# A change to a kernel

A Trainium2 kernel in raw Bass. Each change is traced through the code before it is run; then its result is given, and at the end why.

## The inputs

From the reference program:

~~~python
D_MODEL = 2048
BATCH = 1
SEQ = 256
DEPTH = 1
N_MIXERS = 3
D_FF = 4 * D_MODEL
D_PLE = 256
NORM_EPS = 1e-6
LN_EPS = 1e-5
NEG = -1e30
NSA_HEADS = 16
NSA_KV_HEADS = 4
NSA_HPG = NSA_HEADS // NSA_KV_HEADS
NSA_HEAD_DIM = D_MODEL // NSA_HEADS
NSA_CMP_LEN = 32
NSA_CMP_STRIDE = 16
NSA_CMP_HIDDEN = NSA_HEAD_DIM
NSA_SEL_LEN = 64
NSA_SEL_TOPK = 16
NSA_SEL_LOCAL = 2
NSA_WINDOW = 512
NSA_Q_BLOCK = 32
NSA_FORCE = 1e9
NSA_IN_WIDTH = NSA_HEADS * NSA_HEAD_DIM + 6 * NSA_KV_HEADS * NSA_HEAD_DIM + 3 * NSA_HEADS
CONV_WIDTH = 31
CONV_INNER = D_MODEL
GLA_HEADS = 4
GLA_DK = D_MODEL // 2 // GLA_HEADS
GLA_DV = D_MODEL // GLA_HEADS
GLA_GATE_RANK = 16
GLA_GATE_NORM = 16.0
GLA_CHUNK = 64
GLA_IN_WIDTH = 2 * GLA_HEADS * GLA_DK + 2 * GLA_HEADS * GLA_DV + GLA_GATE_RANK
N_MIXERS_2 = 4
HEAD_DIM = 64
N_HEADS = D_MODEL // HEAD_DIM
N_KV_HEADS = N_HEADS // 4
GQA_GROUP = N_HEADS // N_KV_HEADS
WINDOW = 128
Q_BLOCK = 128
DIFF_HEADS = D_MODEL // (2 * HEAD_DIM)
def setup_inputs(seed=0):
    out = dict(first_inputs(seed))
    for name, value in second_inputs(seed + 1).items():
        if name != "x":
            out[name + "_2"] = value
    return out
def setup_inputs(seed=0):
    import zlib
    import numpy as np
    out = dict(_drawn_inputs(seed))
    spreads = {}
    factors = {'norm_mix': 6.166,
     'norm_ffn': 9.225,
     'norm_ple': 200.0,
     'nsa_cmp_pos_k': 22.749,
     'nsa_cmp_pos_v': 35.265,
     'swa_sinks_2': 3.333,
     'p': 8.0,
     'ple_w_proj': 8.0,
     'ple_w_gate': 8.0}
    for name, (base, spread) in spreads.items():
        noise = np.random.default_rng([zlib.crc32(name.encode()), seed]).standard_normal(out[name].shape)
        drawn = base * np.exp(spread * noise) if base else spread * noise
        out[name] = __import__('jax').numpy.asarray(drawn.astype(out[name].dtype))
    for name, factor in factors.items():
        out[name] = (out[name] * factor).astype(out[name].dtype)
    return out
~~~

## The kernel

This version passes the check below. Parts that the changes do not touch are left out, as marked.

~~~python
from contextlib import ExitStack
import numpy as np
P = 128
S = 256
D = 2048
DT = D // P
QT = S // P
EPS = 1e-6
NEG = -1e30
HEADS, KVG, HPG = 16, 4, 4
CL, CS = 32, 16
NCMP = (S - CL) // CS + 1
NPAD = 32
# ... lines 14 to 16 left out
CH = 16
# ... lines 18 to 29 left out
WIDE = 4 * P
# ... lines 31 to 46 left out
PB, UB, ZB = {}, {}, {}
# ... lines 48 to 51 left out
    PB[_name], UB[_name], ZB[_name] = _p, _u, _z
# ... lines 53 to 70 left out
PO, NPAR = columns([("g_mix", DT), ("g_ffn", DT), ("g_ple", DT), ("g_fin", DT), ("g0", DT), ("g1", DT), ("g2", DT),
# ... lines 72 to 122 left out
def program(nc, xT, pT, wstream, consts, setup, params, grows, xrows, out):
# ... lines 124 to 130 left out
    with ExitStack() as ctx:
# ... lines 132 to 139 left out
        A = sb("A", [P, DT, 2, S], FR)
        H = sb("H", [P, CH, 2, S], FR)
# ... lines 142 to 185 left out
        xN = x[:, :, :].rearrange("p a b -> p (a b)").rearrange("p (t d) -> p t d", t=QT)
# ... lines 187 to 209 left out
        def gain(name, t):
            return par[:, ds(PO[name][0] + t, 1)]
# ... lines 212 to 219 left out
        z_ready = sem("z_ready")
        z_used = sem("z_used")
# ... lines 222 to 247 left out
        in_xr, wo_sq, wo_turned, wo_hi, a1_ready = (sem(n) for n in ("in_xr", "wo_sq", "wo_turned", "wo_hi", "a1_ready"))
# ... lines 249 to 251 left out
        fd_sq, fd_turned, fd_hi, a2_ready = (sem(n) for n in ("fd_sq", "fd_turned", "fd_hi", "a2_ready"))
# ... lines 253 to 276 left out
        def nsa_product(t, e0, e):
            i, cols = (e - e0) // 2, with_cmp(t, e0, e) + (t + 1) * P
# ... lines 279 to 302 left out
        def _(sp):
            g1 = PO["g_mix"][1]
            sp.dma_start(raw[:, 0, 0:WIDE], wstream[0, :, 0:WIDE]).then_inc(half_landed, 16)
            sp.dma_start(raw[:, 0, WIDE:], wstream[0, :, WIDE:]).then_inc(raw_landed[0], 16)
# ... lines 307 to 322 left out
            for t in range(QT):
                for f in range(4):
                    sp.wait_ge(fin_out, 4 * t + f + 1)
                    w = slice(f * WIDE, f * WIDE + WIDE)
                    sp.dma_start(out[:, t, w], xN[:, t, w]).then_inc(out_done, 16)
            sp.wait_ge(out_done, 16 * 4 * QT)
        @block.tensor
        def _(pe):
            pe.sem_inc(piece_used, SLOTS)
            def units(p, p0, u, u0, n, K, moving, ready=None, between={}, narrow=False, banks=4, mixed=0, free=None, begin=0, halved=(), **first):
                blocks = order(n, K, mixed, **first)
                for q in range(begin, len(blocks) // BLK):
# ... lines 335 to 341 left out
                    def arrive(j, k):
# ... lines 343 to 346 left out
                        if ready and j == 0:
                            pe.wait_ge(*ready(k))
                    def cols(i):
# ... lines 350 to 391 left out
            def rows_group(p, p0, u, u0, K, src, ready=None, between={}, upper=False):
                for t in range(QT):
                    if not upper:
                        pe.wait_ge(z_ready, u + t + 1)
                for k in range(K):
                    if ready:
                        pe.wait_ge(*ready(k))
                    if k % 2 == 0:
                        pe.wait_ge(lo_ready, p + (k // 2 + 1))
                    s, w = (p0 + k // 2) % SLOTS, slice(k % 2 * WIDE, k % 2 * WIDE + WIDE)
                    for t in range(QT):
                        tok = slice(t * P, t * P + P)
                        bank = psum[(u0 + t) % 4 + (4 if upper else 0)]
                        nc.tensor.matmul(bank[:, :], src[:, k, 0, tok], whi[:, s, w], start=(k == 0), stop=False)
                        nc.tensor.matmul(bank[:, :], src[:, k, 0, tok], wlo[:, s, w], start=False, stop=False)
                        last = nc.tensor.matmul(bank[:, :], src[:, k, 1, tok], whi[:, s, w], start=False, stop=(k == K - 1))
                    if k % 2 == 1:
                        last.then_inc(piece_used, 1)
                        if k // 2 in between:
                            between[k // 2]()
            def turn_rows(f, lo_done, turned):
                if f:
                    pe.wait_ge(lo_done, 4 * f)
                for d in range(4):
# ... lines 416 to 418 left out
                    last.then_inc(turned, 1)
# ... lines 420 to 434 left out
            def natural(p, u, src, between={}, pitch=1, ready=None, banks=None):
                for k in range(DT):
# ... lines 437 to 441 left out
                    if ready:
                        pe.wait_ge(*ready(k))
# ... lines 444 to 457 left out
            def nsa_scores(n):
# ... lines 459 to 462 left out
                pe.wait_ge(z_used, 4 + ZB["q"] + 4 * g + (2 if n % 3 == 0 else 4))
# ... lines 464 to 473 left out
            def nsa_turn(n):
                _, t, _, _, probs = nsa_block(n)
                pe.wait_ge(nsa["scaled"], n + 1)
                for b in range(2):
# ... lines 478 to 482 left out
                    last.then_inc(nsa["turned"], 1)
# ... lines 484 to 511 left out
            def cmp_turn(g):
                pe.wait_ge(cp_ready, g + 1)
                for t in range(QT):
# ... lines 515 to 517 left out
                    last.then_inc(nsa["turned"], 1)
# ... lines 519 to 567 left out
            natural(PB["cv"] + 1, UB["cv"] + 2, A, {2 * i: lambda i=i: compress(i) for i in range(2 * CL // BLK)}, pitch=2)
# ... lines 569 to 577 left out
            for k in range(DT):
                w = slice(k * 3 * HEADS, (k + 1) * 3 * HEADS)
                if k:
                    nc.tensor.matmul(bank[:, 0:S], wlo[:, s, w], A[:, k, 0, :], start=False, stop=False)
                last = nc.tensor.matmul(bank, whi[:, s, w], A[:, k, :, :], start=(k == 0), stop=(k == DT - 1))
                if not k:
                    nc.tensor.matmul(bank[:, 0:S], wlo[:, s, w], A[:, k, 0, :], start=False, stop=False)
            last.then_inc(gate_sum, 1)
            wk, wv = slice(DT * 3 * HEADS, DT * 3 * HEADS + P), slice(DT * 3 * HEADS + P, DT * 3 * HEADS + 2 * P)
# ... lines 587 to 600 left out
            def turn_gates():
                pe.wait_ge(z_used, 4 + ZB["misc"] + 1)
# ... lines 603 to 607 left out
            units(PB["q"], PB["q"], UB["q"], UB["q"], 16, DT, lambda j, k: A[:, k, :, :], banks=2,
                  between={q: lambda q=q: nsa_after(q) if q else turn_gates() for q in range(32)})
            def turn_wo(f):
                pe.wait_ge(z_ready, 4 + UB["wo"] + 2 * f + 2)
                turn_rows(f, a1_ready, wo_turned)
            def wo_piece(i, f, h):
                p = PB["wo"] + i
                pe.wait_ge(lo_ready, p + 1)
                for k in range(2 * h, 2 * h + 2):
                    w = slice(k % 2 * WIDE, k % 2 * WIDE + WIDE)
                    for t in range(QT):
                        tok = slice(t * P, t * P + P)
                        bank = psum[(UB["wo"] + 2 * f + t) % 4]
                        nc.tensor.matmul(bank[:, :], H[:, k, 0, tok], whi[:, p % SLOTS, w], start=(k == 0), stop=False)
                        nc.tensor.matmul(bank[:, :], H[:, k, 0, tok], wlo[:, p % SLOTS, w], start=False, stop=False)
                        last = nc.tensor.matmul(bank[:, :], H[:, k, 1, tok], whi[:, p % SLOTS, w], start=False, stop=(k == DT - 1))
                last.then_inc(piece_used, 1)
            pe.wait_ge(z_ready, 4 + UB["wo"])
            for i, (f, h) in enumerate(WO_FIRST):
                if (f, h) == (1, 0):
                    pe.wait_ge(nsa["shift"], NBLOCK)
                pe.wait_ge(nsa["o_ready"], h // 2 * 2 + 2)
# ... lines 630 to 637 stand in the diff
                      lambda j, k: A[:, k, :, :], lambda k: (a1_ready, k + 1), **more)
            def chunk(c, first=0):
                _, fd, o = chunk_at(c)
                with pe.Fori(first, 4) as it:
                    hidden(c, it)
                def down(it, f, **more):
                    rows_group(o * 64 + it * 16 + (PB[fd] + 8 * f), PB[fd] + 8 * f, o * 24 + it * 4 + (UB[fd] + 2 * f), UB[fd] + 2 * f, CH, H,
# ... lines 645 to 651 stand in the diff
                            down(it, f)
            def turn_fd(f):
                pe.wait_ge(z_ready, 4 + UB["fd3"] + 2 * f + 2)
                turn_rows(f, a2_ready, fd_turned)
            hidden(0, 0, mixed=1, between={0: lambda: turn_wo(3), NORM_AT["ff0"]: lambda: spread_rs(1)})
            chunk(0, 1)
            with pe.Fori(1, FF_CHUNKS - 1) as c:
                chunk(c)
            pe.wait_ge(p_ready, 2)
            for f in range(4):
                rows_group(PB["proj"] + f, PB["proj"] + f, UB["proj"] + 2 * f, UB["proj"] + 2 * f, 2, pA, upper=(f >= 2))
# ... lines 663 to 666 left out
            for f in range(4):
                rows_group(PB["gate"] + 8 * f, PB["gate"] + 8 * f, UB["gate"] + 2 * f, UB["gate"] + 2 * f, DT, A,
                           lambda k: (a2_ready, k + 1), {3: lambda: turn_gate(f - 1)} if f else {0: lambda: turn_fd(3)})
            natural(PB["v2"], UB["v2"], H, {5: lambda: turn_gate(3)}, ready=lambda k: (a3_ready, k + 1))
            units(PB["k2"], PB["k2"], UB["k2"], UB["k2"], 4, DT, lambda j, k: H[:, k, :, :],
                  between={NORM_AT["k2"]: lambda: spread_rs(2)})
            def swa_scores(n):
# ... lines 674 to 677 left out
                pe.wait_ge(z_used, 4 + ZB["q2"] + 4 * g + (2 if n % 3 == 0 else 4))
# ... lines 679 to 685 left out
            def swa_turn(n):
                _, t, _, _, probs = swa_block(n)
                pe.wait_ge(swa["scaled"], n + 1)
                for b in range(2):
# ... lines 690 to 694 left out
                    last.then_inc(swa["turned"], 1)
# ... lines 696 to 871 left out
        def _(dve):
            V = nc.vector
            dve.sem_inc(z_ready, UB["kv"] + 4)
            def split_lo(i, s):
                dve.wait_ge(hi_ready, i + 1)
                V.tensor_tensor(wlo[:, s, :], raw[:, s, :], whi[:, s, :].bitcast(F32), ALU.subtract).then_inc(lo_ready, 1)
            def body(p, p0, u, u0, zu, z0, n, K, late=None, lag=1, skip=0, short=0, between={}, dst=None, direct=None, add=False,
# ... lines 879 to 881 left out
                for q in range(LEAD, count + max(AHEAD, LEAD + lag)):
# ... lines 883 to 893 left out
                    for j in at.get(q - LEAD, []):
# ... lines 895 to 899 left out
                        if not dst:
                            dve.wait_ge(z_used, zu + (j + 1))
                        if add:
                            steps(V.tensor_tensor(dst(j), dst(j), bank[:, 0:S], ALU.add))
                            V.tensor_tensor(dst(j), dst(j), bank[:, S:2 * S], ALU.add).then_inc(z_ready, 1)
                            continue
                        V.tensor_reduce(dst(j) if dst else z[:, (z0 + j) % 4, :],
                                        bank[:, :].rearrange("p (h c) -> p c h", h=2), AX, ALU.add).then_inc(z_ready, 1)
            steps = Steps(dve, sum_step)
            def rsqrt(dst, var, n):
                dve.wait_ge(root_ready, n)
                steps(V.reciprocal(dst, dst))
                steps(V.scalar_tensor_tensor(var, var, -0.5, dst, ALU.mult, ALU.mult))
                steps(V.tensor_tensor(var, var, dst, ALU.mult))
                return V.scalar_tensor_tensor(dst, var, 1.5, dst, ALU.add, ALU.mult)
# ... lines 915 to 932 left out
            def norm(dst, n):
# ... lines 934 to 936 left out
                return rsqrt(dst, acc[:, :], n)
# ... lines 938 to 941 left out
            def column_norm(var, ssq_of, dst, n):
# ... lines 943 to 945 left out
                return rsqrt(dst, var, n)
# ... lines 947 to 961 left out
                    f, done = divmod(q - LEAD + 1, per)
                    if f and f <= groups and done == 0:
                        dve.wait_ge(piece_used, p + (SLOTS + q - LEAD + 1))
                        evac(f - 1)
            def tiles_lo(dst, name, f, hi_sem, ready):
                for d in range(4 * f, 4 * f + 4):
# ... lines 968 to 973 stand in the diff
            def values_lo(b, t, bank):
                dve.wait_ge(v_high, b * QT + t + 1)
                return V.scalar_tensor_tensor(vlo[:, b, t, :, :], bank.rearrange("p (g d) -> p g d", g=KVG), rcol[:, t:t + 1],
                                              vT[:, b * QT + t, :].bitcast(F32).rearrange("p (g d) -> p g d", g=KVG),
                                              ALU.mult, ALU.subtract)
            def take_values(pieces, u, v0, col):
# ... lines 980 to 994 left out
            def nsa_maxima(n):
                g, t, e0, e1, _ = nsa_block(n)
                c = slice(8 * t + e0, 8 * t + e1)
                if n >= 3:
                    dve.wait_ge(nsa["turned"], 2 * turn_of(n - 3) + 2)
# ... lines 1000 to 1018 left out
            def nsa_pt_lo(n):
                for b in range(2):
                    dve.wait_ge(nsa["pt_hi"], 2 * n + b + 1)
                    V.tensor_tensor(turned_to(b, 1), psum[6 + b][:, :], turned_to(b, 0).bitcast(F32),
                                    ALU.subtract).then_inc(nsa["pt_high" if b else "pt_low"], 1)
            def nsa_lo(n):
                g, t, _, _, _ = nsa_block(n)
                dve.wait_ge(nsa["o_hi"], 2 * g + 2 - t)
                V.tensor_tensor(swa_out(H, n, 1), psum[4 + t][:, :].rearrange("p (r q) -> p r q", r=HPG),
                                swa_out(H, n, 0).bitcast(F32), ALU.subtract).then_inc(nsa["o_ready"], 1)
            def cmp_shift(g):
# ... lines 1030 to 1036 left out
                V.tensor_tensor(cprob[:, :, :, :], cprob[:, :, :, :], cs[:, 0, :, :].unsqueeze(3).to_broadcast([P, QT, HPG, CS]),
                                ALU.subtract).then_inc(c_shift, 1)
            def cmp_probs(g):
# ... lines 1040 to 1047 left out
                if g:
                    dve.wait_ge(nsa["turned"], 2 * (4 * g - 4 + CMP_TURN) + 2)
# ... lines 1050 to 1053 left out
            def cmp_lo(g):
                for i, t in enumerate((1, 0)):
                    dve.wait_ge(pc_hi, 2 * g + i + 1)
                    dst = pcT[NPAD:2 * NPAD, t, :, :]
                    V.tensor_tensor(dst, psum[6 + t][NPAD:2 * NPAD, :].rearrange("p (r q) -> p r q", r=HPG), dst.bitcast(F32),
                                    ALU.subtract).then_inc(nsa["pt_high" if t else "pt_low"], 1)
            dve.wait_ge(in_g, 16)
            def half_split_lo(h, ready):
                w = slice(h * WIDE, h * WIDE + WIDE)
                V.tensor_tensor(wlo[:, 0, w], raw[:, 0, w], whi[:, 0, w].bitcast(F32), ALU.subtract).then_inc(ready, 1)
            for i in range(BLK + AHEAD):
                for t in (2 * i, 2 * i + 1) if i < BLK else ():
                    dve.wait_ge(x0_hi, t + 1)
                    V.scalar_tensor_tensor(A[:, t, 1, :], x[:, t, :], gain("g_mix", t), A[:, t, 0, :].bitcast(F32), ALU.mult,
                                           ALU.subtract).then_inc(a0_ready, 1)
# ... lines 1069 to 1087 left out
            def blocks_c(b, pos):
                dve.wait_ge(z_used, 4 + ZB["kv"] + 4 * b + 4)
# ... lines 1090 to 1095 left out
            def blocks_lo(b):
                dve.wait_ge(blk_hi, b + 1)
                dve.wait_ge(blk_step, 8 * b + 8)
                V.tensor_tensor(blks[:, b, :, 1, :], blkf[:, :, :, :].rearrange("p l g n -> p l (g n)"),
                                blks[:, b, :, 0, :].bitcast(F32), ALU.subtract).then_inc(blk_ready, 1)
# ... lines 1101 to 1126 left out
            def hidden_lo():
                for b in range(2):
                    dve.wait_ge(ch_hi, b + 1)
                    V.tensor_tensor(pA[:, b, 1, 0:P].rearrange("p (g n) -> p g n", g=KVG)[:, :, 0:NCMP],
                                    ch[:, b * 64:b * 64 + NB].rearrange("p (g n) -> p g n", g=KVG),
                                    pA[:, b, 0, 0:P].rearrange("p (g n) -> p g n", g=KVG)[:, :, 0:NCMP].bitcast(F32),
                                    ALU.subtract).then_inc(h1_ready, 1)
# ... lines 1134 to 1139 left out
            dve.wait_ge(z_used, ZB["misc"] + 1)
            V.tensor_reduce(z[0:3 * HEADS, ZB["misc"] % 4, :], psum[u % 4][0:3 * HEADS, :].rearrange("p (h c) -> p c h", h=2),
# ... lines 1142 to 1151 left out
            V.tensor_tensor(vcmp[2 * NPAD:NROW, :, :], vc, vcmp[0:NPAD, :, :].bitcast(F32), ALU.subtract).then_inc(vcmp_ready, 1)
# ... lines 1153 to 1156 left out
            def wo_in(f):
                dve.wait_ge(in_xr, 16)
                for t in range(QT):
                    w = slice(f * WIDE, f * WIDE + WIDE)
                    V.tensor_tensor(xN[:, t, w], xN[:, t, w], psum[(UB["wo"] + 2 * f + t) % 4][:, :], ALU.add).then_inc(z_ready, 1)
            p = PB["q"]
            for i in range(ATT_PIECES + 2):
# ... lines 1164 to 1182 left out
                if i < 32 and i % 2:
                    j = i // 2
                    dve.wait_ge(piece_used, p + SLOTS + i + 1)
                    dve.wait_ge(z_used, ZB["q"] + j + 1)
                    V.tensor_reduce(z[:, (ZB["q"] + j) % 4, :], psum[(UB["q"] + j % 2) % 4][:, :].rearrange("p (h c) -> p c h", h=2),
                                    AX, ALU.add).then_inc(z_ready, 1)
                for f in range(2):
# ... lines 1190 to 1199 stand in the diff
                diagonal(nrs)
            def hidden(c, it, **more):
                ff, _, o = chunk_at(c)
                body(o * 64 + it * 8 + PB[ff], PB[ff], o * 24 + it * 4 + UB[ff], UB[ff], c * 16 + it * 4 + ZB["ff0"], ZB["ff0"],
                     4, DT, **more)
            def chunk(c, first=0):
                _, fd, o = chunk_at(c)
                with dve.Fori(first, 4) as it:
                    hidden(c, it)
                def fd_in(it, f):
                    for t in range(QT):
# ... lines 1211 to 1223 stand in the diff
                V.tensor_tensor(pA[:, k, 1, :], tC[:, k, :], pA[:, k, 0, :].bitcast(F32), ALU.subtract).then_inc(p_ready, 1)
            chunk(0, 1)
            with dve.Fori(1, FF_CHUNKS - 1) as c:
                chunk(c)
            def proj_in(f):
                if f:
                    dve.wait_ge(z_ready, 4 + UB["proj"] + 2 * f)
                V.tensor_copy(yN[:, 0, f * WIDE:f * WIDE + WIDE], psum[(UB["proj"] + 2 * f) % 4 + f // 2 * 4][:, :]).then_inc(z_ready, 1)
# ... lines 1232 to 1237 left out
            def gate_in(f):
                w = slice(f * WIDE, f * WIDE + WIDE)
                for t in range(QT):
                    dve.wait_ge(z_ready, 4 + UB["gate"] + 2 * f + t + 1)
                    steps(V.tensor_tensor(sig[:, t, :], sig[:, t, :], yN[:, t, w], ALU.mult))
                    V.tensor_tensor(yN[:, t, w], xN[:, t, w], sig[:, t, :], ALU.add).then_inc(ple_x, 1)
                    dve.wait_ge(ple_x, 2 * f + t + 1)
                    V.tensor_tensor(xN[:, t, w], yN[:, t, w], gfrow[:, w], ALU.mult).then_inc(ple_gain, 1)
            def gate_lo(f):
                tiles_lo(H, "g0", f, ple_hi, a3_ready)
            dve.wait_ge(in_gf, 16)
            rows_body(PB["gate"], PB["gate"], 8, 4, gate_in,
                      {2: lambda: fd_lo(3), 3: norm_gate, **{8 * f + 5: lambda f=f: gate_lo(f - 1) for f in range(1, 4)}})
# ... lines 1251 to 1265 left out
            body(PB["k2"], PB["k2"], UB["k2"], UB["k2"], ZB["k2"], ZB["k2"], 4, DT, between={NORM_AT["k2"]: rows_k2})
            st = Steps(dve, swa["step"])
            def swa_maxima(n):
# ... lines 1269 to 1273 left out
                if n >= 3:
                    dve.wait_ge(swa["turned"], 2 * n - 4)
# ... lines 1276 to 1283 left out
                V.tensor_tensor(esk[:, c], sink, mx[:, c], ALU.subtract).then_inc(swa["sinkdiff"], 1)
# ... lines 1285 to 1291 left out
            def swa_copy(n):
                dve.wait_ge(swa["turned"], 2 * n + 2)
                V.tensor_copy(swa_turned_to(n, 1), psum[7][:, :].rearrange("p (e q) -> p e q", e=4)).then_inc(swa["pt_dve"], 1)
            def swa_lo(n):
                g, t, _, _, _ = swa_block(n)
                dve.wait_ge(swa["o_hi"], 2 * g + 2 - t)
                V.tensor_tensor(swa_out(A, n, 1), psum[4 + t][:, :].rearrange("p (r q) -> p r q", r=HPG),
                                swa_out(A, n, 0).bitcast(F32), ALU.subtract).then_inc(swa["o_ready"], 1)
# ... lines 1300 to 1305 left out
            for i in range(ATT_PIECES + 2):
# ... lines 1307 to 1316 left out
                if i < 32 and i % 2:
                    j = i // 2
                    dve.wait_ge(piece_used, p + SLOTS + i + 1)
                    dve.wait_ge(z_used, ZB["q2"] + j + 1)
# ... lines 1321 to 1340 left out
            def post_add(t, f):
# ... lines 1342 to 1344 left out
                V.scalar_tensor_tensor(xN[:, t, w], yN[:, t, w], frs[:, t:t + 1], xN[:, t, w], ALU.mult, ALU.add).then_inc(post_x, 1)
            def post_lo(d):
                dve.wait_ge(post_hi, d + 1)
                V.scalar_tensor_tensor(A[:, d, 1, :], psum[4 + d % 4][:, 0:S], gain("g2", d),
                                       A[:, d, 0, :].bitcast(F32), ALU.mult, ALU.subtract).then_inc(a4_ready, 1)
# ... lines 1350 to 1352 left out
            def post_lo_half(d, t):
                tok = slice(t * P, t * P + P)
                dve.wait_ge(post_hi if t else post_half_hi, d + 1)
                V.scalar_tensor_tensor(A[:, d, 1, tok], psum[4 + d][:, tok], gain("g2", d),
                                       A[:, d, 0, tok].bitcast(F32), ALU.mult, ALU.subtract).then_inc(a4_ready if t else post_half_lo, 1)
# ... lines 1358 to 1391 left out
            for c, n in enumerate(CHUNKS2):
# ... lines 1393 to 1399 left out
                def down2_in(it, f):
                    for t in range(QT):
                        dst = yN[:, t, ds((it * 2 + f) * WIDE, WIDE)]
                        bank = psum[(UB[dn] + 2 * f + t) % 4][:, :]
                        if c == 0:
                            V.tensor_copy(dst, bank).then_inc(z_ready, 1)
                        else:
                            V.tensor_tensor(dst, dst, bank, ALU.add).then_inc(z_ready, 1)
# ... lines 1408 to 1426 left out
            for t in range(QT):
                c = slice(t, t + 1)
                w = slice(3 * WIDE, 4 * WIDE)
# ... lines 1430 to 1441 left out
                for f in range(4):
                    w = slice(f * WIDE, f * WIDE + WIDE)
                    V.scalar_tensor_tensor(xN[:, t, w], lastg[:, t, :] if f == 3 else yN[:, t, w], frs[:, c], xN[:, t, w],
                                           ALU.mult, ALU.add).then_inc(fin_out, 1)
        @block.scalar
        def _(act):
            C = nc.scalar
            def warm(function):
                C.activation(scratch[:, :], ones[:, 0:1], function)
            def split_hi(i, s, lap):
                act.wait_ge(raw_landed[s], lap)
                act.wait_ge(piece_used, i + 1)
                C.copy(whi[:, s, :], raw[:, s, :]).then_inc(hi_ready, 1)
# ... lines 1455 to 1475 left out
                for q in range(LEAD, pieces + AHEAD):
                    if AHEAD <= q < pieces + AHEAD - short:
                        split(p, p0, q, pieces, it)
                    if q - LEAD in between:
                        between[q - LEAD]()
            def tiles_hi(dst, name, f, turned, hi_sem):
# ... lines 1482 to 1487 stand in the diff
                    if i >= 2:
                        act.wait_ge(sq_sem, i - 1)
                    C.activation(gjunk[:, t, :], src[:, t, f * WIDE:f * WIDE + WIDE], ACT.Square,
                                 accum_out=out_ssq[:, t, f:f + 1]).then_inc(sq_sem, 1)
            def load_bias(m):
                windows = bass.AP(tensor=bias_rows, offset=4 * m * RB + 1, ap=[[1, P], [RB, 4], [1, 2 * P]])
                act.dma_start(bias[:, m % 4, :, :] if m % 4 < 3 else pAf, windows).then_inc(bias_in[m % 4], 16)
            def nsa_exp(n):
                _, t, e0, e1, _ = nsa_block(n)
                act.wait_ge(nsa["shift"], n + 1)
                for e in range(e0, e1):
                    i = 8 * t + e
                    last = C.activation(nsa_probs(n, e), nsa_probs(n, e), ACT.Exp, bias=nmx[:, i:i + 1],
                                        accum_out=sums[:, i:i + 1])
                last.then_inc(nsa["exp"], 1)
            def nsa_pt_hi(n):
                for b in range(2):
                    act.wait_ge(nsa["turned"], 2 * turn_of(n) + b + 1)
                    C.copy(turned_to(b, 0), psum[6 + b][:, :]).then_inc(nsa["pt_hi"], 1)
            def nsa_hi(n):
                g, t, _, _, _ = nsa_block(n)
                act.wait_ge(nsa["o_done"], 2 * g + 2 - t)
                C.copy(swa_out(H, n, 0), psum[4 + t][:, :].rearrange("p (r q) -> p r q", r=HPG)).then_inc(nsa["o_hi"], 1)
            def cmp_exp(g):
                act.wait_ge(c_shift, g + 1)
                C.activation(cprob[:, :, :, :], cprob[:, :, :, :], ACT.Exp).then_inc(c_exp, 1)
            def cmp_hi(g):
                act.wait_ge(nsa["turned"], 2 * (4 * g + CMP_TURN) + 2)
                for t in (1, 0):
                    C.copy(pcT[:, t, :, :], psum[6 + t][0:NROW, :].rearrange("p (r q) -> p r q", r=HPG)).then_inc(pc_hi, 1)
            def root(n, dst, var=acc[:, :]):
                act.wait_ge(var_ready, n)
                C.activation(dst, var, ACT.Sqrt).then_inc(root_ready, 1)
            def root_of_last(t, n, sq_sem):
                act.wait_ge(var_ready, n)
                act.wait_ge(sq_sem, 7 + t)
                C.activation(frs[:, t:t + 1], ssq[:, t, 3:4], ACT.Sqrt, bias=pvar[:, t:t + 1], scale=1.0 / D).then_inc(root_ready, 1)
# ... lines 1525 to 1531 left out
            for i in range(BLK + AHEAD):
                if i < BLK:
                    act.wait_ge(in_x[i], 16)
                    for t in (2 * i, 2 * i + 1):
                        C.activation(A[:, t, 0, :], x[:, t, :], ACT.Copy, scale=gain("g_mix", t)).then_inc(x0_hi, 1)
                        if t == 0:
                            act.wait_ge(half_landed, 16)
                            C.copy(whi[:, 0, 0:WIDE], raw[:, 0, 0:WIDE]).then_inc(half_hi, 1)
                if i == 0:
                    act.wait_ge(raw_landed[0], 16)
                    C.copy(whi[:, 0, WIDE:], raw[:, 0, WIDE:]).then_inc(hi_ready, 1)
                else:
                    split(0, 0, i, 0, 0)
                for b in (2 * (i - BLK), 2 * (i - BLK) + 1) if BLK <= i < BLK + 4 else ():
                    C.activation(y[:, 2 * b:2 * b + 2, :], x[:, 2 * b:2 * b + 2, :], ACT.Square).then_inc(x0_sq, 1)
            act.wait_ge(in_c, 16)
            def project(st, it, **more):
                body(it * 8 + PB[st], PB[st], it, 4, DT, **more)
# ... lines 1550 to 1552 left out
            act.wait_ge(a0_ready, DT)
            act.wait_ge(x0_sq, BLK)
            act.dma_start(x[:, :, :].rearrange("p a b -> p (a b)"), xrows).then_inc(in_xr, 16)
            def blocks_hi(b):
                act.wait_ge(blk_step, 8 * b + 8)
                C.copy(blks[:, b, :, 0, :], blkf[:, :, :, :].rearrange("p l g n -> p l (g n)")).then_inc(blk_hi, 1)
# ... lines 1559 to 1565 left out
            for b in range(2):
                last = C.activation(csig[:, b * 64:b * 64 + NB], psum[6][:, b * 64:b * 64 + NB], ACT.Sigmoid)
# ... lines 1568 to 1570 left out
            for b in range(2):
                C.copy(pA[:, b, 0, 0:P].rearrange("p (g n) -> p g n", g=KVG)[:, :, 0:NCMP],
# ... lines 1573 to 1575 left out
            for i in range(ATT_PIECES + 2):
# ... lines 1577 to 1580 left out
                if i == 2:
                    act.wait_ge(gates_turned, 1)
                    C.activation(gts[:, :, :], psum[7][:, 0:QT * 3 * HEADS].rearrange("p (t c) -> p t c", t=QT),
# ... lines 1584 to 1604 left out
                    cmp_exp(g)
                for n in nsa_due("exp", i):
                    nsa_exp(n)
                if i == 44:
                    act.dma_start(tC[:, 0:2, :], pT).then_inc(in_p, 16)
                    act.dma_start(gfrow, grows[0].partition_broadcast(P)).then_inc(in_gf, 16)
            def wo_squares(f):
# ... lines 1612 to 1618 stand in the diff
            def hidden(c, it, **more):
                ff, _, o = chunk_at(c)
                def relu_squared(j):
                    i = c * 16 + it * 4 + j
                    act.wait_ge(z_used, c * 16 + it * 4 + (4 + ZB["ff0"] + j + 1))
                    C.activation(tA[:, j, :], zr[:, j, :], ACT.Relu).then_inc(ff_relu, 1)
                    act.wait_ge(ff_relu, i + 1)
                    C.activation(part(H, it * 4 + j, 0), tA[:, j, :], ACT.Square).then_inc(ff_hi, 1)
                body(o * 64 + it * 8 + PB[ff], PB[ff], o * 8 + it, 4, DT, relu_squared, **more)
# ... lines 1628 to 1631 left out
                if isinstance(c, int) and c:
                    rows_body(PB[fd], PB[fd], 0, 32, {**{8 * f: lambda f=f: fd_squares(f - 1) for f in range(1, 4)},
                                                      **{8 * f + 3: lambda f=f: fd_hi_of(f - 1) for f in range(1, 4)}})
                else:
                    with act.Fori(0, 2) as it:
                        rows_body(o * 64 + it * 16 + PB[fd], PB[fd], o * 4 + it, 16)
            def fd_squares(f):
# ... lines 1639 to 1645 stand in the diff
                C.copy(pA[:, k, 0, :], tC[:, k, :]).then_inc(p_hi, 1)
            chunk(0, 1)
            with act.Fori(1, FF_CHUNKS - 1) as c:
                chunk(c)
            def proj_in(f):
                act.wait_ge(z_ready, 4 + UB["proj"] + 2 * f + 1)
                C.copy(yN[:, 1, f * WIDE:f * WIDE + WIDE], psum[(UB["proj"] + 2 * f + 1) % 4 + f // 2 * 4][:, :]).then_inc(z_ready, 1)
            rows_body(PB["proj"], PB["proj"], 0, 4, {f: lambda f=f: proj_in(f) for f in range(4)})
            chunk(FF_CHUNKS - 1)
            def gate_sigmoid(f):
# ... lines 1656 to 1659 left out
                for t in range(QT):
                    C.activation(sig[:, t, :], psum[(UB["gate"] + 2 * f + t) % 4][:, :], ACT.Sigmoid,
                                 scale=nrs[:, t:t + 1]).then_inc(z_ready, 1)
            def gate_squares(f):
# ... lines 1664 to 1666 left out
                squares(xN, f, ssqB, ple_sq, 2, 4)
            def gate_hi(f):
                tiles_hi(H, "g0", f, ple_turned, ple_hi)
# ... lines 1670 to 1685 left out
            body(PB["k2"], PB["k2"], 0, 4, DT)
# ... lines 1687 to 1690 left out
            def swa_exp(n):
# ... lines 1692 to 1697 left out
                for e in range(e0, e1):
                    i = 8 * t + e
                    last = C.activation(probs[:, e - e0, :], probs[:, e - e0, :], ACT.Exp, bias=nmx[:, i:i + 1],
# ... lines 1701 to 1703 left out
                C.activation(esk[:, c], esk[:, c], ACT.Exp).then_inc(swa["sinkexp"], 1)
            def swa_copy(n):
                act.wait_ge(swa["turned"], 2 * n + 1)
                C.copy(swa_turned_to(n, 0), psum[6][:, :].rearrange("p (e q) -> p e q", e=4)).then_inc(swa["pt_act"], 1)
            def swa_hi(n):
                g, t, _, _, _ = swa_block(n)
                act.wait_ge(swa["o_done"], 2 * g + 2 - t)
                C.copy(swa_out(A, n, 0), psum[4 + t][:, :].rearrange("p (r q) -> p r q", r=HPG)).then_inc(swa["o_hi"], 1)
            def square(t, f):
# ... lines 1713 to 1718 left out
                C.activation(junk[:, t, :], psum[(UB["wo2"] + 2 * f + t) % 4][:, :], ACT.Square, accum_out=ssq[:, t, f:f + 1]).then_inc(wo2_sq, 1)
            def square_x(t, f):
# ... lines 1721 to 1724 left out
                C.activation(junk[:, i % 2, :], xN[:, t, f * WIDE:f * WIDE + WIDE], ACT.Square, accum_out=xssq[:, t, f:f + 1]).then_inc(post_sq, 1)
            def post_hi_of(d):
                act.wait_ge(post_turned, d + 1)
                C.activation(A[:, d, 0, :], psum[4 + d % 4][:, 0:S], ACT.Copy, scale=gain("g2", d)).then_inc(post_hi, 1)
            warm(ACT.Exp)
            for i in range(ATT_PIECES + 2):
# ... lines 1731 to 1738 left out
                if i == 38:
                    act.wait_ge(swa["turned"], 2 * NBLOCK)
# ... lines 1741 to 1746 left out
            for i in range(13):
# ... lines 1748 to 1752 left out
                if 3 <= i < 11:
                    t, w = i % QT, slice((i - 3) // QT * WIDE, (i - 3) // QT * WIDE + WIDE)
                    C.activation(xN[:, t, w], xN[:, t, w], ACT.Copy, scale=rs3c[:, t:t + 1]).then_inc(x_scaled, 1)
# ... lines 1756 to 1761 left out
            def post_hi_half(d, t):
                tok = slice(t * P, t * P + P)
                act.wait_ge(post_turned if t else half_turned, d + 1)
                C.activation(A[:, d, 0, tok], psum[4 + d][:, tok], ACT.Copy, scale=gain("g2", d)).then_inc(post_hi if t else post_half_hi, 1)
# ... lines 1766 to 1784 left out
            for c, n in enumerate(CHUNKS2):
                up, dn = f"up{c}", f"dn{c}"
                def tap(j):
                    act.wait_ge(z_used, 4 + ZB[up] + j + 1)
                    C.activation(c0[:, j % 2, :], ub[:, j % 4, 0:S], ACT.Copy,
                                 scale=par[:, ds(PO["conv"][0] + 3 * (2 * t0 + j), 1)]).then_inc(up_c0, 1)
                def tail(j):
                    if j % 2 == 0:
                        act.wait_ge(up_conv, 2 * t0 + j + 1)
                        C.activation(tC[:, j % 4, :], tB[:, j % 4, :], ACT.Sigmoid).then_inc(up_sig, 1)
                    else:
                        act.wait_ge(up_h, t0 + j // 2 + 1)
                        C.copy(part(H, j // 2, 0), zr[:, j % 4, :]).then_inc(up_hi, 1)
# ... lines 1798 to 1823 left out
        def _(pool):
            G = nc.gpsimd
            pool.sem_inc(z_used, 4)
            G.memset(ones[:, :], 1.0).then_inc(ones_set, 1)
            def take(u, z0, j, fn):
                pool.wait_ge(z_ready, u + (4 + j + 1))
                fn(z[:, (z0 + j) % 4, :]).then_inc(z_used, 1)
# ... lines 1831 to 1840 left out
            for b in range(2):
                with pool.Fori(0, 2) as it:
                    for j in range(4):
                        dst = kvc if b == 0 else keys
# ... lines 1845 to 1866 left out
            def chunk(c):
                ff, fd, o = chunk_at(c)
                with pool.Fori(0, 4) as it:
                    for j in range(4):
# ... lines 1871 to 1876 left out
                        G.tensor_tensor(part(H, it * 4 + j, 1), tB[:, j, :], part(H, it * 4 + j, 0).bitcast(F32),
                                        ALU.subtract).then_inc(ff_ready, 1)
# ... lines 1879 to 1899 left out
            for c, n in enumerate(CHUNKS2):
# ... lines 1901 to 1912 left out
                def product_lo(i):
                    pool.wait_ge(up_h, t0 + i + 1)
                    pool.wait_ge(up_hi, t0 + i + 1)
                    G.tensor_tensor(part(H, i, 1), zr[:, 2 * i % 4 + 1, :], part(H, i, 0).bitcast(F32), ALU.subtract).then_inc(up_ready, 1)
# ... lines 1917 to 1943 left out
def kernel(**inp):
# ... lines 1945 to 1953 left out
    def rows(w):
# ... lines 1955 to 1977 left out
    up, down = a["ffn_w_up_2"][0], a["ffn_w_down_2"][0]
# ... lines 1979 to 2021 left out
~~~

## The check

Each version is built for the chip and then run in the instruction-level simulator with its race detector on. The run must end, and the outputs must be finite and agree with the reference within bounds. A version can fail by a data race, a semaphore race, a deadlock, NaN or inf, wrong values, a read of memory that it has not written, or a refusal by the build. The simulator fills memory that was never written with NaN and refuses most reads of bytes that still belong to an earlier tile.

## Change 1, to the kernel above

~~~diff
--- before.py
+++ after.py
@@ -630,8 +630,7 @@
                 wo_piece(i, f, h)
                 nsa_after(32 + i)
             for f in range(2, 4):
-                rows_group(PB["wo"] + 8 * f, PB["wo"] + 8 * f, UB["wo"] + 2 * f, UB["wo"] + 2 * f, DT, H,
-                           between={2: lambda: turn_wo(2)} if f == 3 else {1: lambda: turn_wo(0), 4: lambda: turn_wo(1)})
+                rows_group(PB["wo"] + 8 * f, PB["wo"] + 8 * f, UB["wo"] + 2 * f, UB["wo"] + 2 * f, DT, H)
             def hidden(c, it, **more):
                 ff, _, o = chunk_at(c)
                 units(o * 64 + it * 8 + PB[ff], PB[ff], o * 24 + it * 4 + UB[ff], UB[ff], 4, DT,
@@ -645,7 +644,7 @@
                                lambda k: (ff_ready, c * CH + (k + 1)), **more)
                 if isinstance(c, int) and c:
                     for f in range(4):
-                        down(f // 2, f % 2, between={2: lambda: turn_fd(f - 1)} if f else {})
+                        down(f // 2, f % 2)
                 else:
                     with pe.Fori(0, 2) as it:
                         for f in range(2):
@@ -968,6 +967,18 @@
                     dve.wait_ge(hi_sem, d + 1)
                     V.scalar_tensor_tensor(dst[:, d, 1, :], psum[4 + d % 4][:, 0:S], gain(name, d), dst[:, d, 0, :].bitcast(F32),
                                            ALU.mult, ALU.subtract).then_inc(ready, 1)
+            def turn_quarters(f, i0, turned):
+                for i in (i0, i0 + 1):
+                    rows = xN[32 * i:32 * i + 32, :, f * WIDE:f * WIDE + WIDE].rearrange("p t (d c) -> p d t c", c=P)
+                    for j in range(4):
+                        cols = z[32 * j:32 * j + 32, :, :].rearrange("p d (t c) -> p d t c", t=QT)
+                        last = V.transpose(cols[:, :, :, 32 * i:32 * i + 32], rows[:, :, :, 32 * j:32 * j + 32])
+                    last.then_inc(turned, 1)
+            def turned_lo(dst, name, f, hi_sem, ready):
+                for d in range(4 * f, 4 * f + 4):
+                    dve.wait_ge(hi_sem, d + 1)
+                    V.scalar_tensor_tensor(dst[:, d, 1, :], z[:, d % 4, :], gain(name, d), dst[:, d, 0, :].bitcast(F32),
+                                           ALU.mult, ALU.subtract).then_inc(ready, 1)
             def first_values():
                 for t in range(QT):
                     V.tensor_scalar(vT[:, t, :], psum[FIRST_BANKS[t]][:, :], rcol[:, t:t + 1], None, ALU.mult).then_inc(v_high, 1)
@@ -1190,10 +1201,21 @@
                     if i == 32 + WO_FIRST.index((f, 7)) + 1:
                         dve.wait_ge(piece_used, p + SLOTS + i)
                         wo_in(f)
+            def wo_turn(f, i0):
+                if i0 == 0:
+                    dve.wait_ge(z_ready, 4 + UB["wo"] + 2 * f + 2)
+                if f == 0:
+                    dve.wait_ge(z_used, 4 + ZB["wo"])
+                turn_quarters(f, i0, wo_turned)
             def wo_lo(f):
-                tiles_lo(A, "g_ffn", f, wo_hi, a1_ready)
+                if f < 3:
+                    turned_lo(A, "g_ffn", f, wo_hi, a1_ready)
+                else:
+                    tiles_lo(A, "g_ffn", f, wo_hi, a1_ready)
             rows_body(PB["wo"] + 16, PB["wo"] + 16, 8, 2, lambda f: wo_in(f + 2),
-                      {3: lambda: wo_lo(0), 6: lambda: wo_lo(1), 12: lambda: wo_lo(2)})
+                      {0: lambda: wo_turn(0, 0), 1: lambda: wo_turn(0, 2), 3: lambda: wo_lo(0), 4: lambda: wo_turn(1, 0),
+                       5: lambda: wo_turn(1, 2), 6: lambda: wo_lo(1), 9: lambda: wo_turn(2, 0), 10: lambda: wo_turn(2, 2),
+                       12: lambda: wo_lo(2)})
             def norm_ff():
                 dve.wait_ge(wo_sq, 8)
                 steps(column_norm(nvar, ssqA, nrs, 2))
@@ -1211,13 +1233,23 @@
                         dst = xN[:, t, ds((it * 2 + f) * WIDE, WIDE)]
                         V.tensor_tensor(dst, dst, psum[(UB[fd] + 2 * f + t) % 4][:, :], ALU.add).then_inc(z_ready, 1)
                 if isinstance(c, int) and c:
+                    turns = {8 * f + 8 + i: lambda f=f, i=i: fd_turn(f, 2 * i) for f in range(3) for i in range(2)}
                     rows_body(PB[fd], PB[fd], 8, 4, lambda f: fd_in(f // 2, f % 2),
-                              {8 * f + 4: lambda f=f: fd_lo(f - 1) for f in range(1, 4)})
+                              {**turns, **{8 * f + 4: lambda f=f: fd_lo(f - 1) for f in range(1, 4)}})
                 else:
                     with dve.Fori(0, 2) as it:
                         rows_body(o * 64 + it * 16 + PB[fd], PB[fd], 8, 2, lambda f: fd_in(it, f))
+            def fd_turn(f, i0):
+                if i0 == 0:
+                    dve.wait_ge(z_ready, 4 + UB["fd3"] + 2 * f + 2)
+                if f == 0:
+                    dve.wait_ge(z_used, 4 + ZB["fd3"])
+                turn_quarters(f, i0, fd_turned)
             def fd_lo(f):
-                tiles_lo(A, "g_ple", f, fd_hi, a2_ready)
+                if f < 3:
+                    turned_lo(A, "g_ple", f, fd_hi, a2_ready)
+                else:
+                    tiles_lo(A, "g_ple", f, fd_hi, a2_ready)
             hidden(0, 0, mixed=1, between={1: lambda: wo_lo(3), 2: norm_ff, NORM_AT["ff0"]: lambda: take_rs(2, 0)})
             for k in range(2):
                 dve.wait_ge(p_hi, k + 1)
@@ -1482,6 +1514,10 @@
                 for d in range(4 * f, 4 * f + 4):
                     act.wait_ge(turned, d + 1)
                     C.activation(dst[:, d, 0, :], psum[4 + d % 4][:, 0:S], ACT.Copy, scale=gain(name, d)).then_inc(hi_sem, 1)
+            def turned_hi(dst, name, f, turned, hi_sem):
+                act.wait_ge(turned, 4 * f + 4)
+                for d in range(4 * f, 4 * f + 4):
+                    C.activation(dst[:, d, 0, :], z[:, d % 4, :], ACT.Copy, scale=gain(name, d)).then_inc(hi_sem, 1)
             def squares(src, f, out_ssq, sq_sem, i0=0, per=QT):
                 for t in range(QT):
                     i = i0 + per * f + t
@@ -1612,7 +1648,10 @@
                 act.wait_ge(z_ready, 4 + UB["wo"] + 2 * f + 2)
                 squares(xN, f, ssqA, wo_sq)
             def wo_hi_of(f):
-                tiles_hi(A, "g_ffn", f, wo_turned, wo_hi)
+                if f < 3:
+                    turned_hi(A, "g_ffn", f, wo_turned, wo_hi)
+                else:
+                    tiles_hi(A, "g_ffn", f, wo_turned, wo_hi)
             rows_body(PB["wo"] + 16, PB["wo"] + 16, 0, 16, {
                 0: lambda: wo_squares(0), 1: lambda: wo_squares(1), 2: lambda: wo_hi_of(0), 5: lambda: wo_hi_of(1),
                 8: lambda: wo_squares(2), 11: lambda: wo_hi_of(2)})
@@ -1639,7 +1678,10 @@
                 act.wait_ge(z_ready, 4 + UB["fd3"] + 2 * f + 2)
                 squares(xN, f, ssqA, fd_sq)
             def fd_hi_of(f):
-                tiles_hi(A, "g_ple", f, fd_turned, fd_hi)
+                if f < 3:
+                    turned_hi(A, "g_ple", f, fd_turned, fd_hi)
+                else:
+                    tiles_hi(A, "g_ple", f, fd_turned, fd_hi)
             hidden(0, 0, mixed=1, between={0: lambda: wo_squares(3), 1: lambda: wo_hi_of(3), 2: lambda: root(2, nrs, nvar)})
             act.wait_ge(in_p, 16)
             for k in range(2):
~~~

### Trace

1. The hunks, in order.
 - PE, wo groups f=2,3: drops turn_wo(0..2) from `between`. These wrote banks 4 to 7 and incremented `wo_turned`.
 - PE, last chunk: drops turn_fd(0..2).
 - DVE: adds `turn_quarters` (reads xN, writes z, increments `turned`) and `turned_lo` (reads z and A half 0, writes A half 1).
 - DVE: adds wo_turn and splits wo_lo by f, with keys 0, 1, 3, 4, 5, 6, 9, 10, 12.
 - DVE: adds fd_turn and splits fd_lo, with turn keys 8, 9, 16, 17, 24, 25.
 - ACT: adds `turned_hi` (reads z, writes A half 0); wo_hi_of and fd_hi_of choose it for f<3.

2. Shapes and indices of `turn_quarters`. xN is [128, 2, 2048]; `rows` for i is [32, 4, 2, 128] as (p, d, t, c), and its slice is [32, 4, 2, 32]. `cols` from z[32j.., :, :] is [32, 4, 2, 128] with a 32-wide slice at 32i. Eight 32x32 blocks result. The Trainium skill says the VectorE transpose works on independent 32x32 blocks, SBUF to SBUF. So z[32j+a, d, 128t+32i+b] = xN[32i+b, t, f*512+128d+32j+a]. First trip: i=0, j=0 fills feature rows 0..31, tokens 0..31 and 128..159. Last: i=3, j=3 fills rows 96..127, tokens 96..127 and 224..255. All 16 (i, j) pairs cover z[128, 4, 256], which is the [feature, token] layout that `psum[4 + d % 4][:, 0:S]` held. The instruction has one input, so the rule about two SBUF inputs in different quadrants does not apply. Start partitions are multiples of 32. Whether the builder takes three free dimensions is not printed.

3. Does the count of `turned` agree with its waiters? Each i increments once: calls (f,0) and (f,2) give 2 each, 4 per f. `act.wait_ge(turned, 4 * f + 4)` waits for 4, 8, 12. For f=3, `tiles_hi` waits for 13..16, met by PE's turn_rows(3), one per d. Could a DVE increment and a PE increment meet the same wait? PE first passes `pe.wait_ge(lo_done, 4 * f)` with 12. DVE gives a1_ready its twelfth increment only after wo_hi 12, which ACT gives after wo_turned 12. The two producers are ordered, for fd too through a2_ready.

4. Only j=3 carries the increment; do j=0..2 land? They are earlier instructions on the same engine, whose queue the Trainium skill describes as strict FIFO, with completion-time increments and a held start after each op. The last one's completion follows theirs.

5. Does the transpose read finished xN? `V.tensor_tensor(xN..., ALU.add).then_inc(z_ready, 1)` writes it, and wo_turn(f,0) waits z_ready at `4 + UB["wo"] + 2 * f + 2`, both t. The call (f,2) follows on the same engine. wo_in(0) and wo_in(1) run in the attention loop at (f,7); wo_in(2) runs when q-LEAD+1 = 8, that is key 7, before key 9. For fd, evac at keys 7, 15, 23 precedes 8, 16, 24. A wait on an increment that has been issued earlier cannot hang.

6. Is z free at the first turn? z is a four-slot ring: DVE writes, the consumer increments z_used, which starts at 4. `dve.wait_ge(z_used, 4 + ZB["wo"])` asks for every use before wo to be consumed; the same holds for fd3 after the sixteen products of the last up chunk. Earlier DVE reductions into z are finished, since their consumers waited on z_ready.

7. Can turn f+1 overwrite z while ACT reads turn f? DVE order is 0, 1, then wo_lo(0) at 3, then 4. `dve.wait_ge(hi_sem, d + 1)` for d=0..3 means ACT's four copies have completed. DVE's own reads precede its next writes in queue order. Keys 5, 6, 9 and 10, 12 repeat this. For fd: 8, 9, 12, 16, 17, 20, 24, 25, 28. Last trip: after key 12 the next z writer is hidden(0,0), and after key 28 it is k2; both come later on DVE, with wo_hi or fd_hi at 12 already awaited. Closed.

8. Does DVE read its own z without a wait? `turned_lo` waits hi_sem, which ACT gives only after turned reached 4f+4; that chain includes the transposes' completion.

9. A half 0 is overwritten by ACT. Formerly wo_turned from PE showed that PE's reads of A for q were done. Now DVE's increment stands there: before it, DVE waits `piece_used` at `p + SLOTS + i` for wo pieces, which PE issues after the q matmuls, and the Trainium skill says matmuls complete in program order. For fd, fd_in waits on fd3 pieces, behind all up matmuls reading A. The ordering remains.

10. Removed PE waits and banks 4 to 7. The first PE transpose is now turn_wo(3). It waits a1_ready 12, given by DVE after its nsa_lo reads; those wait o_hi, after ACT's copies of banks 4 and 5. Banks 6 and 7 were read by nsa_pt_hi and nsa_pt_lo before the o_ready chain closed. For turn_fd(3), the proj banks 4 to 7 are read by proj_in on both engines before the last chunk's later work; a2_ready 12 depends on both queues. No bank conflict shows.

11. Can ACT and DVE block each other? ACT key 2 waits turned 4, given at DVE key 1. ACT key 5 waits 8, given at DVE key 5, which needs at most the split of that key; ACT's loop calls split before `between`. DVE key 3 needs wo_hi from ACT key 2, already passed. ACT key 11 waits 12, given at DVE key 10. For fd, ACT keys 11, 19, 27 follow DVE keys 9, 17, 25. PE needs only lo_ready and z_ready there, and for fd also ff_ready. No cycle.

12. Do z's bytes have another name? `gjunk[:, t, :]` takes 2*512 fp32 per partition, 4 KiB, as z does, and ACT writes it in squares at keys 0, 1, 8. The declaration of gjunk is left out, so an overlay on z is not shown and is not assumed.

13. Weighing. The riskiest new access is the reuse of z across turns; `dve.wait_ge(hi_sem, d + 1)` in turned_lo closes it, and z_used closes the first use. What remains is unseen: an alias of gjunk and the builder's view of the transpose pattern. The forecast is that the version passes.

Verdict before the run: it passes the check (chance of passing: 73 in 100).

### Result

The version failed with a data race.

~~~text
RaceCondition: Single-core race (core 0)
WRITE(z) without proper synchronization with prior op READ(z) which is DVE instruction #488, but this WRITE is only synchronized with DVE instructions through #485.
Prior Instruction I-8961 : DVE TensorScalarPtr wait:S[wo_hi]>=1 out=[dt.float32r@A_set+256:[[8192, 128], [1, 256]]] in=[dt.float32@z_set:[[1024, 128], [1, 256]], dt.float32@par_set+16:[[488, 128], [1, 1]], dt.float32@A_set:[[8192, 128], [1, 256]]] op0=AluOpType.mult reverse0=False op1=AluOpType.subtract reverse1=False apply_transpose=False is_tensor_scalar_addr=False is_scalar_tensor_tensor=True is_tensor_tensor_scan=False negate_second_output=False  update:S[a1_ready]++1
Current Instruction I-8971 : DVE StreamTranspose wait:S[z_ready]>=49 out=[dt.float32@z_set:[[1024, 32], [128, 8], [1, 32]]] in=[dt.float32@x_set+512:[[4096, 32], [128, 4], [2048, 2], [1, 32]]] 
~~~

## Trying a fix

The message pairs a DVE write of `z` with an earlier DVE read. I-8961 (#488) is `turned_lo` for d=0: it waits `wo_hi` at 1 and gives `a1_ready`. I-8971 is the first transpose of `wo_turn(1, 0)`: input offset 512 is f=1, and it waits `z_ready` at 49. Key 3 reads `z`, key 4 rewrites it. `wo_hi` covers only ACT's reads, and nothing waits for DVE's own, so synchronization reaches only #485. Step 7 relied on queue order there. The added `wo_turn` set this off. A repair must wait for the four `turned_lo` completions before the next turn. `a1_ready` and `a2_ready` count them, 4 per f, so a wait added at turn f above 0 is for 4 * f, once, at its first half.

~~~diff
--- before.py
+++ after.py
@@ -1207,4 +1207,6 @@
                 if f == 0:
                     dve.wait_ge(z_used, 4 + ZB["wo"])
+                elif i0 == 0:
+                    dve.wait_ge(a1_ready, 4 * f)
                 turn_quarters(f, i0, wo_turned)
             def wo_lo(f):
@@ -1245,4 +1247,6 @@
                 if f == 0:
                     dve.wait_ge(z_used, 4 + ZB["fd3"])
+                elif i0 == 0:
+                    dve.wait_ge(a2_ready, 4 * f)
                 turn_quarters(f, i0, fd_turned)
             def fd_lo(f):
~~~

Turns 1 and 2 now wait for 4 and 8 completed `turned_lo` reads, all issued earlier on DVE, so the waits cannot block. After turn 2, the next reductions into `z` follow PE pieces that needed all sixteen `a1_ready` or `a2_ready` counts. The transposes of one turn write separate blocks. What remains is a fault hidden behind this one, in the fd phase or in left-out lines that use banks 4 to 7 or `z`. Chance of passing: 82 in 100.

The patched version passed the check.

The run confirms that `dve.wait_ge(a1_ready, 4 * f)` removes the reported race and that the whole passes; the patched version was not run on a chip. It cures the fault and keeps the change, giving up only overlap between a turn and the preceding `turned_lo` reads. The a2_ready wait was not tested alone. The forecast's order for later reductions into `z` rests partly on left-out lines of `body`, a guess there.

## Why change 1 failed

The rule that decides comes from the message: queue order on DVE does not count as synchronization, so a rewrite needs a wait that covers the completion of the earlier read, or an explicit drain. Before the change these values stood in PSUM, and PE's `pe.wait_ge(lo_done, 4 * f)` in `turn_rows` held each rewrite back. The change dropped the calls for f below 3 and gave `wo_turn(1, 0)` no such wait.

For the chip the case is unclear. The Trainium skill calls the queue strict FIFO, yet reports stale same-engine read-after-write; neither the message nor the passing run shows what a chip would do with this write-after-read.

The trace in hindsight. Step 7 reached the exact place and closed it wrongly: "DVE's own reads precede its next writes in queue order." Queue order was taken as completion order without a check. Step 13 repeated the error: it named the reuse of z as the riskiest access and took `dve.wait_ge(hi_sem, d + 1)` to close it. Step 3 had quoted `pe.wait_ge(lo_done, 4 * f)`, the wait that `wo_turn(1, 0)` lacked, but only weighed it for f=3.

Step 4 also argued from the queue, and its "held start after each op" claims too much, since only some ops are held. Its conclusion stands, because a wait on the increment of j=3 covers the earlier transposes (the message counts synchronization "through #485"), and the patched version passed with that increment unchanged. Step 6 rests on the waits on z_used and z_ready, and the message does not touch it.

The printed code shows the kernel's practice: in `gate_in`, DVE itself does `.then_inc(ple_x, 1)` and then `dve.wait_ge(ple_x, 2 * f + t + 1)` before its next op, which reads what the first wrote.

Step 9's guard of A half 0 stands unchanged in the patched version, which passed. Step 12's question about gjunk found no fault.

To carry over. When one VectorE instruction reads a buffer and a later VectorE instruction rewrites it, look for an explicit drain between them or a wait that is ordered after the reader's completion: on the reader's own semaphore, on that of a later VectorE compute instruction, or on a step of another engine that itself waited for the read. A wait on another engine's use that does not follow the read does not supply it.
